# A change to a kernel

A Trainium2 kernel in Tile for eight cores. Each change is traced through the code before it is run; then its result is given, and at the end why.

## The inputs

From the reference program:

~~~python
D_MODEL = 1024
BATCH = 1
SEQ = 512
DEPTH = 1
CHUNK = 64
EPS = 1e-6
D_MIX = D_MODEL
ATT_HEADS = 8
ATT_KV_HEADS = 2
ATT_HEAD_DIM = 64
ATT_REP = ATT_HEADS // ATT_KV_HEADS
WINDOW = 128
WIN_CHUNKS = WINDOW // CHUNK
ATT_WIDTH = ATT_HEADS * ATT_HEAD_DIM
KV_WIDTH = ATT_KV_HEADS * ATT_HEAD_DIM
SGU_WIDTH = D_MIX - ATT_WIDTH
SGU_GROUPS = 4
SGU_GROUP_DIM = SGU_WIDTH // SGU_GROUPS
SGU_LEN = 128
IN_WIDTH = ATT_WIDTH + 2 * KV_WIDTH + 2 * SGU_WIDTH
PEER_HEADS = 8
N_KEYS = 128
N_EXPERTS = N_KEYS * N_KEYS
PEER_TOPK = 16
D_KEY = 256
D_HALF = D_KEY // 2
PEER_TOKEN_BLOCK = 128
kernel_name = "hybrid_swa_sink_gmlp_peer_block"
_drawn_inputs = setup_float32
def setup_float32(seed: int = 0) -> dict:
    key = jax.random.key(0)
    ks = jax.random.split(key, 20)
    D = D_MODEL
    nrm = lambda k, shape, s: jax.random.normal(k, shape, jnp.float32) * s
    gain = lambda k: 1.0 + nrm(k, (DEPTH, D), 0.05)
    return {
        "x": nrm(ks[0], (BATCH, SEQ, D), 1.0),
        "c": nrm(ks[1], (BATCH, D), 1.0),
        "w_ada": nrm(ks[2], (DEPTH, D, 6 * D), 0.5 * D ** -0.5),
        "b_ada": nrm(ks[3], (DEPTH, 6 * D), 0.01),
        "g_pre_mix": gain(ks[4]),
        "g_post_mix": gain(ks[5]),
        "g_pre_ffn": gain(ks[6]),
        "g_post_ffn": gain(ks[7]),
        "w_in": nrm(ks[8], (DEPTH, D, IN_WIDTH), D ** -0.5),
        "attn_sinks": nrm(ks[9], (DEPTH, ATT_HEADS), 1.0),
        "sgu_norm": 1.0 + nrm(ks[10], (DEPTH, SGU_WIDTH), 0.05),
        "sgu_w": nrm(ks[11], (DEPTH, SGU_GROUPS, SGU_LEN, SGU_LEN), SGU_LEN ** -0.5),
        "sgu_b": 1.0 + nrm(ks[12], (DEPTH, SGU_GROUPS, SGU_LEN), 0.1),
        "w_out": nrm(ks[13], (DEPTH, D_MIX, D), D_MIX ** -0.5),
        "peer_query": nrm(ks[14], (DEPTH, D, PEER_HEADS * D_KEY), D ** -0.5),
        "peer_keys": nrm(ks[15], (DEPTH, PEER_HEADS, 2, N_KEYS, D_HALF), D_HALF ** -0.5),
        "peer_down": nrm(ks[16], (DEPTH, N_EXPERTS, D), D ** -0.5),
        "peer_up": nrm(ks[17], (DEPTH, N_EXPERTS, D), D ** -0.5),
    }
def setup_float32(seed=0):
    import zlib
    import numpy as np
    out = dict(_drawn_inputs(seed))
    spreads = {}
    factors = {'g_post_ffn': 4.136, 'attn_sinks': 4.288}
    for name, (base, spread) in spreads.items():
        noise = np.random.default_rng([zlib.crc32(name.encode()), seed]).standard_normal(out[name].shape)
        drawn = base * np.exp(spread * noise) if base else spread * noise
        out[name] = __import__('jax').numpy.asarray(drawn.astype(out[name].dtype))
    for name, factor in factors.items():
        out[name] = (out[name] * factor).astype(out[name].dtype)
    return out
def setup_inputs():
    return {k: jnp.asarray(v).astype(jnp.bfloat16) for k, v in setup_float32(0).items()}
~~~

## The kernel

This version passes the check below.

~~~python
import numpy as np
import ml_dtypes
from contextlib import ExitStack
import concourse.bass as bass
import concourse.tile as tile
from concourse import mybir
F32 = mybir.dt.float32
BF = mybir.dt.bfloat16
F16 = mybir.dt.float16
I32 = mybir.dt.int32
ACT = mybir.ActivationFunctionType
ALU = mybir.AluOpType
AX = mybir.AxisListType
ET = mybir.EngineType
CORES = ("core_a", "core_b", "hbm")
GROUPS = [list(range(8))]
EPS = 1e-6
MAGIC = 8388608.0
NLE = "natural_log_exp_and_others"
def input_shard_spec():
    return {
        "sgu_w": (None, None, "hbm", None),
        "sgu_b": (None, None, "hbm"),
        "peer_query": (None, None, CORES),
        "peer_keys": (None, CORES, None, None, None),
        "peer_down": (None, CORES, None),
        "peer_up": (None, CORES, None),
    }
def kernel(tc, ins, outs):
    nc = tc.nc
    out = outs[0]
    flags_np = np.zeros((8, 128, 4), np.float32)
    for r in range(8):
        flags_np[r, :, 0] = r % 2
        flags_np[r, :, 1] = -1e30 if r == 0 else 0.0
        flags_np[r, :, 2] = (r + 1) % 2
    flags_d = nc.inline_tensor(flags_np, name="flags_c")
    p_, c_, q_ = np.ogrid[:128, :4, :64]
    sel_d = nc.inline_tensor((q_ == p_ % 16 * 4 + c_).astype(ml_dtypes.bfloat16).reshape(128, 256), name="sel_c")
    blk_np = np.zeros((128, 192), np.float32)
    blk_np[:, 0:128] = np.arange(128)[:, None] // 8 == np.arange(128)[None] // 8
    blk_np[0:64, 128:192] = np.arange(64)[:, None] // 4 == np.arange(64)[None] // 4
    blk_d = nc.inline_tensor(blk_np, name="blk_c")
    sy, sc, gp, ve, te = nc.sync, nc.scalar, nc.gpsimd, nc.vector, nc.tensor
    pid = gp.partition_id()
    spid = sy.partition_id()
    with ExitStack() as stack:
        cst = stack.enter_context(tc.tile_pool(name="cst", bufs=1))
        psum = stack.enter_context(tc.tile_pool(name="psum", bufs=8, space=bass.MemoryType.PSUM))
        stack.enter_context(tc.manual_schedule(engines={ET.PE, ET.DVE, ET.Activation, ET.Pool, ET.SP}))
        def ps(name, dt=F32):
            return psum.tile([128, 512 if dt == F32 else 1024], dt, tag="ps", name=name)
        def T(pool, name, shape, dt, **kw):
            return pool.tile(shape, dt, name=name, **kw)
        downT = T(cst, "downT", [128, 8, 2048], BF)
        wq = T(cst, "wq", [128, 8, 256], BF)
        keysT = T(cst, "keysT", [128, 2, 128], BF)
        HK = (3, 5)
        hall = [T(cst, f"hall{hf}", [128, 8, HK[hf], 64], BF) for hf in range(2)]
        lall = T(cst, "lall", [128, 8, 8, 64], BF)
        ident = T(cst, "ident", [128, 128], F32)
        identb = T(cst, "identb", [128, 128], BF)
        ident16 = T(cst, "ident16", [128, 128], F16)
        iotab = T(cst, "iotab", [128, 128], BF)
        iotai = T(cst, "iotai", [128, 128], I32)
        selb = T(cst, "selb", [128, 4, 64], BF)
        blk = T(cst, "blk", [128, 192], F32)
        onesf = T(cst, "onesf", [128, 128], F32)
        onesb = T(cst, "onesb", [128, 128], BF)
        epsT = T(cst, "epsT", [128, 1], F32)
        flags = T(cst, "flags", [128, 4], F32)
        modall = T(cst, "modall", [128, 48], F32)
        modc = T(cst, "modc", [128, 48], F32)
        pc = T(cst, "pc", [128, 84], F32)
        scr = T(cst, "scr", [1, 8], F32)
        scrb = T(cst, "scrb", [1, 8], BF)
        gg2 = T(cst, "gg2", [128, 8], F32)
        x1T = T(cst, "x1T", [128, 8, 64], F32)
        h2h = [T(cst, f"h2h{hf}", [128, HK[hf], 64], BF) for hf in range(2)]
        h2l = T(cst, "h2l", [128, 8, 64], BF)
        x1f = T(cst, "x1f", [128, 3, 128], F32)
        ggf = T(cst, "ggf", [128, 128], F32)
        ggl = T(cst, "ggl", [64, 256], F32)
        fs = ExitStack()
        fr = fs.enter_context(tc.tile_pool(name="front", bufs=1))
        xt = T(fr, "xt", [128, 1024], BF)
        crow = T(fr, "crow", [8, 128], BF)
        prow = T(fr, "prow", [84, 128], BF)
        ADA = ((0, 3), (24, 2), (40, 1))
        w_ada = [T(cst if e == 2 else fr, f"w_ada{e}", [128, 8, n * 128], BF) for e, (_, n) in enumerate(ADA)]
        wi_sv = T(fr, "wi_sv", [128, 8, 512], BF)
        wi_su = T(fr, "wi_su", [128, 8, 512], BF)
        wi_qkv = T(fr, "wi_qkv", [128, 8, 768], BF)
        w_out = T(fr, "w_out", [128, 8, 1024], BF)
        keysn = T(cst, "keysn", [128, 2, 128], BF)
        modl = [T(cst if e == 2 else fr, f"modl{e}", [128, n], F32) for e, (_, n) in enumerate(ADA)]
        col = lambda ap: ap.rearrange("(k p) -> k p", p=128)
        wa = ins["w_ada"][0].rearrange("(k p) n -> p k n", p=128)
        wi = ins["w_in"][0].rearrange("(k p) n -> p k n", p=128)
        wo = ins["w_out"][0]
        def load_ada(e):
            c0, n = ADA[e]
            for k0 in (0, 4):
                sy.dma_start(out=w_ada[e][:, k0:k0 + 4, :],
                             in_=wa[:, k0:k0 + 4, bass.ds(spid * (n * 128) + c0 * 128, n * 128)])
        def load_wi(w, k0, k1, c0, c1):
            sy.dma_start(out=w[:, k0:k1, :], in_=wi[:, k0:k1, c0:c1])
        load_wi(wi_sv, 0, 4, 1280, 1792)
        wsn = T(fr, "wsn", [64, 4, 128], BF)
        wsr = T(fr, "wsr", [64, 4, 128], BF)
        sgw = ins["sgu_w"][0].rearrange("g i j -> i g j")
        sy.dma_start(out=wsr[:], in_=sgw)
        load_ada(0)
        load_wi(wi_sv, 4, 8, 1280, 1792)
        sy.dma_start(out=flags[:], in_=flags_d[bass.ds(spid, 1), :, :].rearrange("o p f -> (o p) f"))
        gains = ("g_pre_mix", "g_post_mix", "g_pre_ffn", "g_post_ffn")
        for i in (0, 1):
            sy.dma_start(out=prow[i * 8:i * 8 + 8, :], in_=col(ins[gains[i]][0]))
        load_wi(wi_qkv, 0, 3, 0, 768)
        dns = []
        def load_down(*parts):
            for i in parts:
                if i % 2 == 0:
                    dns.append(T(cst, f"dn{i // 2}", [128, 2, 1024], BF, tag="dn", bufs=5))
                sy.dma_start(out=dns[i // 2][:, i % 2, :], in_=ins["peer_down"][0, i * 128:i * 128 + 128, :])
        sc.dma_start(out=crow[:], in_=col(ins["c"][0]))
        sc.dma_start(out=prow[36:84, :], in_=col(ins["b_ada"][0]))
        sc.dma_start(out=prow[32:36, :], in_=col(ins["sgu_norm"][0]))
        for i in (2, 3):
            sc.dma_start(out=prow[i * 8:i * 8 + 8, :], in_=col(ins[gains[i]][0]))
        gp.dma_start(out=xt[64:128, :], in_=ins["x"][0, bass.ds(pid * 64, 64), :])
        gp.dma_start(out=xt[0:64, :], in_=ins["x"][0, bass.ds(((pid + 7) % 8) * 64, 64), :])
        gp.iota(iotai[:], [[1, 128]], base=0, channel_multiplier=0)
        iotap = T(fr, "iotap", [128, 1], I32)
        gp.iota(iotap[:], [[1, 1]], base=0, channel_multiplier=1)
        bB = T(fr, "bB", [128, 4, 64], F32)
        brow = T(fr, "brow", [1, 4, 64], BF)
        gp.dma_start(out=brow[:], in_=ins["sgu_b"][0:1])
        sinkb = T(fr, "sinkb", [128, 4], BF)
        for b in range(2):
            gp.dma_start(out=sinkb[64 * b:64 * b + 64, :],
                         in_=ins["attn_sinks"][0:1, 4 * b:4 * b + 4].broadcast_to([64, 4]))
        qbd = T(fr, "qbd", [128, 4, 128], F16)
        gp.memset(qbd[:], 0.0)
        mrow = T(fr, "mrow", [1, 4, 128], BF)
        gp.memset(mrow[:], 0.0)
        ve.memset(onesf[:], 1.0)
        ve.memset(onesb[:], 1.0)
        ve.memset(epsT[:], EPS)
        junk = T(fr, "junk", [128, 512], BF)
        ve.memset(junk[:], 0.0)
        sc.preload_act_table_set(NLE)
        def warm(n):
            pj = ps("pj")
            for _ in range(n):
                te.matmul(pj[:], onesb[:], junk[:], start=True, stop=True)
        iotf = T(fr, "iotf", [128, 129], F32)
        ve.tensor_copy(iotf[:, 0:128], iotai[:])
        ve.tensor_copy(iotf[:, 128:129], iotap[:])
        ve.tensor_scalar(ident[:], iotf[:, 0:128], iotf[:, 128:129], None, ALU.is_equal)
        ve.tensor_copy(identb[:], ident[:])
        pp = ps("pp", BF)
        warm(6)
        te.transpose(pp[:, 0:8], crow[:], identb[0:8, 0:8])
        ccol = T(fr, "ccol", [128, 8], F32)
        ve.tensor_copy(ccol[:], pp[:, 0:8])
        warm(10)
        cs = T(fr, "cs", [128, 4, 8], F32)
        cb = T(cst, "cb", [128, 8, 2], BF)
        sc.activation(cs[:, 0], ccol[:], ACT.Exp, scale=-1.0)
        ve.tensor_scalar(cs[:, 1], cs[:, 0], 1.0, None, ALU.add)
        ve.reciprocal(cs[:, 2], cs[:, 1])
        ve.tensor_tensor(cs[:, 3], cs[:, 2], ccol[:], ALU.mult)
        ve.tensor_copy(cb[:, :, 0], cs[:, 3])
        ve.tensor_tensor(cb[:, :, 1], cs[:, 3], cb[:, :, 0], ALU.subtract)
        ve.tensor_copy(ident16[:], ident[:])
        ve.tensor_copy(iotab[:], iotai[:])
        def mod_local(e):
            n = ADA[e][1]
            pm = ps("pm")
            pm3 = pm[:, 0:2 * n].rearrange("p (j e) -> p j e", e=2)
            for j in range(n):
                for k in range(8):
                    te.matmul(pm3[:, j, :], w_ada[e][:, k, j * 128:j * 128 + 128], cb[:, k, :],
                              start=(k == 0), stop=(k == 7))
            return pm3
        def mod_send(e, pm3):
            c0, n = ADA[e]
            ve.tensor_reduce(modl[e][:], pm3[:], AX.X, ALU.add)
            if e < 2:
                sy.dma_start(out=scr[:, e:e + 1], in_=modl[e][0:1, 0:1])
            dst = modall[:, c0:c0 + 8 * n].rearrange("p (r j) -> p r j", r=8)
            with tc.collective(replica_groups=GROUPS, shared_outs=[dst], sems=1, stream=f"mod{e}") as cc:
                inc = cc.remote_dma_broadcast_einops(dst, modl[e][:], remote_sem=cc.sems[0],
                                                     repeat="R p f -> S p R f")
                cc.wait_inc(cc.sems[0], inc, acquire=[dst])
        def mod_add(e):
            c0, n = ADA[e]
            s = slice(c0, c0 + 8 * n)
            ve.tensor_tensor(modc[:, s], modall[:, s], pc[:, 36 + c0:36 + c0 + 8 * n], ALU.add)
        ssx = T(fr, "ssx", [128, 4], F32)
        sqj = T(fr, "sqj", [128, 1024], BF)
        sc.activation(sqj[:], xt[:], ACT.Square, accum_out=ssx[:, 0:1])
        sc.activation(ssx[:, 1:2], ssx[:, 0:1], ACT.Ln, scale=1.0 / 1024, bias=epsT[:])
        sc.activation(ssx[:, 2:3], ssx[:, 1:2], ACT.Exp, scale=-0.5)
        pxT = ps("pxT", BF)
        pxT3 = pxT[:].rearrange("p (k t) -> p k t", k=8)
        for k in range(8):
            te.transpose(pxT3[:, k, :], xt[:, k * 128:k * 128 + 128], identb[:])
        pm0 = mod_local(0)
        dg = T(fr, "dg", [128, 128], F32)
        ve.tensor_scalar(dg[:], ident[:], ssx[:, 2:3], None, ALU.mult)
        mod_send(0, pm0)
        load_wi(wi_qkv, 3, 6, 0, 768)
        load_wi(wi_qkv, 6, 8, 0, 768)
        sy.dma_start(out=wi_su[:], in_=wi[:, :, 768:1280])
        load_ada(1)
        for n0, n1 in ((0, 512), (512, 768), (768, 1024)):
            sy.dma_start(out=w_out[:, 4:8, n0:n1], in_=wo[512:1024, n0:n1].rearrange("(g p) n -> p g n", p=128))
            for b in range(2):
                sy.dma_start(out=w_out[64 * b:64 * b + 64, 0:4, n0:n1],
                             in_=wo[256 * b:256 * b + 256, n0:n1].rearrange("(i c) n -> c i n", c=64))
        prs = ps("prs")
        te.matmul(prs[:, 0:128], onesf[:], dg[:], start=True, stop=True)
        pp2 = ps("pp2", BF)
        te.transpose(pp2[:, 0:84], prow[:], identb[0:84, 0:84])
        sc.copy(pc[:], pp2[:, 0:84])
        rsB = T(fr, "rsB", [128, 128], F32)
        ve.tensor_copy(rsB[:], prs[:, 0:128])
        xnT = T(fr, "xnT", [128, 8, 128], F32)
        ve.tensor_tensor(xnT[:], pxT3[:], rsB[:].unsqueeze(1).broadcast_to([128, 8, 128]), ALU.mult)
        sc.preload_act_table(ACT.Gelu)
        warm(6)
        mod_add(0)
        gs1 = T(fr, "gs1", [128, 8], F32)
        ve.scalar_tensor_tensor(gs1[:], modc[:, 8:16], 1.0, pc[:, 0:8], ALU.add, ALU.mult)
        gg1 = T(fr, "gg1", [128, 8], F32)
        gs2 = T(fr, "gs2", [128, 8], F32)
        sh2 = modc[:, 24:32]
        h1 = T(fr, "h1", [128, 8, 128], F16)
        for k in range(8):
            if k in (2, 5, 7):
                sc.activation(h1[:, k, :], xnT[:, k, :], ACT.Identity, bias=modc[:, k:k + 1], scale=gs1[:, k:k + 1])
            else:
                ve.tensor_scalar(h1[:, k, :], xnT[:, k, :], gs1[:, k:k + 1], modc[:, k:k + 1], ALU.mult, ALU.add)
        xT = T(fr, "xT", [128, 8, 64], F32)
        sc.copy(xT[:], pxT3[:, :, 64:128])
        sqx = T(fr, "sqx", [128, 8, 64], BF)
        sc.activation(sqx[:], xT[:], ACT.Square)
        ve.tensor_tensor(gg1[:], modc[:, 16:24], pc[:, 8:16], ALU.mult)
        ve.tensor_scalar(wsn[:], wsr[:], flags[0:64, 0:1], None, ALU.mult)
        ve.scalar_tensor_tensor(wsn[:, :, 64:128], wsr[:, :, 0:64], flags[0:64, 2:3], wsn[:, :, 64:128],
                                ALU.mult, ALU.add)
        ve.tensor_scalar(mrow[:, :, 0:64], mrow[:, :, 64:128], flags[0:1, 1:2], None, ALU.add)
        sink = T(fr, "sink", [128, 4], F32)
        ve.tensor_copy(sink[:], sinkb[:])
        nsink = T(fr, "nsink", [128, 4], F32)
        ve.tensor_scalar(nsink[:], sinkb[:], -1.0, None, ALU.mult)
        def proj_tok(dst, w):
            for k in range(8):
                te.matmul(dst, h1[:, k, :], w(k), start=(k == 0), stop=(k == 7))
        def proj_col(dst, w, t0):
            for k in range(8):
                te.matmul(dst, w(k), h1[:, k, t0:128], start=(k == 0), stop=(k == 7))
        state = {"i": 0}
        pds = {}
        def dtrans(n):
            for _ in range(n):
                i1 = state["i"]
                if i1 >= 16:
                    return
                state["i"] += 1
                pd = pds[i1] = ps("pd", BF)
                for k in range(8):
                    te.transpose(pd[:, k * 128:k * 128 + 128], dns[i1 // 2][:, i1 % 2, k * 128:k * 128 + 128],
                                 identb[:])
        def dcopy(i1, eng):
            dst = downT[:, :, i1 * 128:i1 * 128 + 128]
            src = pds.pop(i1)[:].rearrange("p (k e) -> p k e", k=8)
            if eng is sc:
                sc.copy(dst, src)
            else:
                ve.tensor_copy(dst, src)
        psv = ps("psv")
        proj_tok(psv[:], lambda k: wi_sv[:, k, :])
        gv = T(fr, "gv", [128, 512], F32)
        sc.activation(gv[:], psv[:], ACT.Gelu)
        sc.preload_act_table_set(NLE)
        pws = ps("pws", BF)
        for g in range(4):
            te.transpose(pws[:, g * 64:g * 64 + 64], wsn[:, g, :], identb[0:64, 0:64])
        pb = ps("pb")
        te.matmul(pb[:, 0:256], onesb[0:1, :], brow[:].rearrange("p g t -> p (g t)"), start=True, stop=True)
        wsT = T(fr, "wsT", [128, 4, 64], BF)
        ve.tensor_copy(wsT[:], pws[:, 0:256].rearrange("p (g i) -> p g i", g=4))
        wqp = T(fr, "wqp", [128, 8, 4, 2, 64], BF)
        KS = ((0, 6), (6, 8))
        for k0, k1 in KS:
            for i in range(4):
                ve.tensor_copy(wqp[:, k0:k1, i], wi_qkv[:, k0:k1, 0:512].rearrange(
                    "p k (b i c) -> p k i b c", b=2, i=4)[:, :, i])
        pk, pv = ps("pk"), ps("pv")
        pqs = [ps("pq") for _ in range(4)]
        for k0, k1 in KS:
            for k in range(k0, k1):
                te.matmul(pk[:, 0:128], wi_qkv[:, k, 512:640], h1[:, k, :], start=(k == 0), stop=(k == 7))
            for k in range(k0, k1):
                te.matmul(pv[:, 0:128], h1[:, k, :], wi_qkv[:, k, 640:768], start=(k == 0), stop=(k == 7))
            for i in range(4):
                for k in range(k0, k1):
                    te.matmul(pqs[i][:, 0:64], wqp[:, k, i].rearrange("p b c -> p (b c)"), h1[:, k, 64:128],
                              start=(k == 0), stop=(k == 7))
        kT = T(fr, "kT", [128, 128], F16)
        sc.copy(kT[:], pk[:, 0:128])
        for i in range(4):
            for b in range(2):
                r = slice(64 * b, 64 * b + 64)
                ve.tensor_scalar(qbd[r, i, r], pqs[i][r, 0:64], 0.125, None, ALU.mult)
        vv = T(fr, "vv", [128, 128], F16)
        sc.copy(vv[:], pv[:, 0:128])
        sc.copy(bB[:], pb[:, 0:256].rearrange("p (g t) -> p g t", g=4))
        st = T(fr, "st", [128, 12], F32)
        ve.bn_stats(st[:, 0:6], gv[:])
        ve.bn_aggr(st[:, 6:8], st[:, 0:6])
        sc.activation(st[:, 8:9], st[:, 7:8], ACT.Ln, bias=epsT[:])
        sc.activation(st[:, 9:10], st[:, 8:9], ACT.Exp, scale=-0.5)
        pS = ps("pS")
        pS3 = pS[:].rearrange("p (i k) -> p i k", i=4)
        for i in range(4):
            te.matmul(pS3[:, i, :], onesb[0:1, :], mrow[:, i, :], start=True, stop=False)
            te.matmul(pS3[:, i, :], qbd[:, i, :], kT[:], start=False, stop=True)
        am = T(fr, "am", [128, 8, 4], F32)
        ve.tensor_reduce(am[:, 0, :], pS3[:], AX.X, ALU.max)
        ve.scalar_tensor_tensor(am[:, 2, :], am[:, 0, :], -1.0, nsink[:], ALU.mult, ALU.min)
        ve.tensor_tensor(am[:, 4, :], sink[:], am[:, 2, :], ALU.add)
        vn = T(fr, "vn", [128, 512], F16)
        ve.tensor_scalar(vn[:], gv[:], st[:, 6:7], st[:, 9:10], ALU.subtract, ALU.mult)
        psu = ps("psu")
        psu3 = psu[:, 0:256].rearrange("p (g t) -> p g t", g=4)
        for g in range(4):
            proj_col(psu3[:, g, :], lambda k: wi_su[:, k, g * 128:g * 128 + 128], 64)
        pmx = ps("pmx")
        for g in range(4):
            te.matmul(pmx[:, g * 64:g * 64 + 64], vn[:, g * 128:g * 128 + 128], wsT[:, g, :], start=True, stop=True)
        pm1 = mod_local(1)
        px3 = ps("px3")
        for k in range(8):
            te.matmul(px3[:, 0:64], onesb[:], sqx[:, k, :], start=(k == 0), stop=(k == 7))
        warm(4)
        pe = T(fr, "pe", [128, 4, 128], F16)
        for i in range(4):
            sc.activation(pe[:, i, :], pS3[:, i, :], ACT.Exp, bias=am[:, 2, i:i + 1], accum_out=am[:, 3, i:i + 1])
        sc.activation(am[:, 5, :], am[:, 4, :], ACT.Exp)
        sc.preload_act_table(ACT.Gelu)
        mixed = T(fr, "mixed", [128, 4, 64], F32)
        for g in range(4):
            ve.scalar_tensor_tensor(mixed[:, g, :], pmx[:, g * 64:g * 64 + 64], pc[:, 32 + g:33 + g],
                                    bB[:, g, :], ALU.mult, ALU.add)
        mod_send(1, pm1)
        ch = ExitStack()
        cch = ch.enter_context(tc.collective(replica_groups=GROUPS, sems=3, stream="h2",
                                             shared_outs=[hall[0][:], hall[1][:], lall[:]]))
        load_down(*range(9))
        s3 = T(fr, "s3", [128, 64], F32)
        ve.tensor_copy(s3[:], px3[:, 0:64])
        ve.tensor_tensor(am[:, 6, :], am[:, 3, :], am[:, 5, :], ALU.add)
        ve.reciprocal(am[:, 7, :], am[:, 6, :])
        pn = T(fr, "pn", [128, 4, 128], F16)
        for i in range(4):
            ve.tensor_scalar(pn[:, i, :], pe[:, i, :], am[:, 7, i:i + 1], None, ALU.mult)
        uT = T(fr, "uT", [128, 4, 64], F32)
        sc.activation(uT[:], psu3[:], ACT.Gelu)
        sc.preload_act_table_set(NLE)
        pPT = ps("pPT", F16)
        for i in range(4):
            te.transpose(pPT[:, i * 128:i * 128 + 128], pn[:, i, :], ident16[:])
        warm(2)
        cat = T(fr, "cat", [128, 8, 64], F16)
        PT = T(fr, "PT", [128, 2, 4, 64], F16)
        ve.tensor_copy(PT[:].rearrange("p b i q -> p i b q"),
                       pPT[:, 0:512].rearrange("p (i b q) -> p i b q", i=4, b=2))
        ve.tensor_tensor(cat[:, 4:8, :], mixed[:], uT[:], ALU.mult)
        pO = ps("pO")
        for b in range(2):
            r = slice(64 * b, 64 * b + 64)
            te.matmul(pO[r, 0:256], vv[:, r], PT[:, b].rearrange("p i q -> p (i q)"), start=True, stop=True)
        warm(1)
        ve.tensor_copy(cat[:, 0:4, :], pO[:, 0:256].rearrange("p (i q) -> p i q", i=4))
        bc8 = lambda ap: ap.unsqueeze(2).broadcast_to([128, ap.shape[1], 64])
        bct = lambda ap, n: ap.unsqueeze(1).broadcast_to([128, n, 64])
        H = (slice(0, HK[0]), slice(HK[0], 8))
        rst = T(fr, "rst", [128, 6, 64], F32)
        comb = T(fr, "comb", [128, 8, 3, 64], BF)
        mixg = T(fr, "mixg", [128, 8, 64], F32)
        mg2 = T(fr, "mg2", [128, 8, 64], F32)
        xg2 = T(fr, "xg2", [128, 8, 64], F32)
        tmp = T(fr, "tmp", [128, 8, 64], F32)
        tmp2 = T(fr, "tmp2", [128, 8, 64], F32)
        h2 = T(fr, "h2", [128, 8, 64], F32)
        gxT = T(fr, "gxT", [128, 8, 64], F32)
        gp.tensor_tensor(gxT[:], xT[:], bc8(gg1[:]), ALU.mult)
        pss1 = ps("pss1")
        for n0, n1 in ((0, 4), (4, 6), (6, 8)):
            pmix = ps("pmix")
            for n in range(n0, n1):
                for m in range(8):
                    te.matmul(pmix[:, (n - n0) * 64:(n - n0) * 64 + 64], w_out[:, m, n * 128:n * 128 + 128],
                              cat[:, m, :], start=(m == 0), stop=(m == 7))
            pmix3 = pmix[:, 0:(n1 - n0) * 64].rearrange("p (n t) -> p n t", t=64)
            h = slice(n0, n1)
            ve.tensor_tensor(mixg[:, h], pmix3[:], bc8(gg1[:, h]), ALU.mult)
            ve.tensor_tensor(comb[:, h, 2, :], pmix3[:], gxT[:, h], ALU.mult)
            sc.activation(comb[:, h, 1, :], mixg[:, h], ACT.Square)
            sc.activation(comb[:, h, 0, :], pmix3[:], ACT.Square)
        for k in range(8):
            te.matmul(pss1[:, 0:192], onesb[:], comb[:, k].rearrange("p v t -> p (v t)"), start=(k == 0), stop=(k == 7))
        mod_add(1)
        ve.scalar_tensor_tensor(gs2[:], modc[:, 32:40], 1.0, pc[:, 16:24], ALU.add, ALU.mult)
        for hf in range(2):
            gp.tensor_tensor(xg2[:, H[hf]], xT[:, H[hf]], bc8(gs2[:, H[hf]]), ALU.mult)
        ve.tensor_tensor(mg2[:, H[0]], mixg[:, H[0]], bc8(gs2[:, H[0]]), ALU.mult)
        gp.tensor_tensor(mg2[:, H[1]], mixg[:, H[1]], bc8(gs2[:, H[1]]), ALU.mult)
        r1 = rst[:, 0, :]
        r2 = rst[:, 1, :]
        sc.activation(r1, pss1[:, 0:64], ACT.Ln, scale=1.0 / 1024, bias=epsT[:])
        sc.activation(r1, r1, ACT.Exp, scale=-0.5)
        dtrans(2)
        dcopy(0, sc)
        dtrans(7)
        ve.tensor_tensor(rst[:, 2, :], r1, pss1[:, 64:128], ALU.mult)
        ve.scalar_tensor_tensor(rst[:, 3, :], pss1[:, 128:192], 2.0, rst[:, 2, :], ALU.mult, ALU.add)
        ve.tensor_tensor(rst[:, 4, :], rst[:, 3, :], r1, ALU.mult)
        ve.tensor_tensor(rst[:, 5, :], rst[:, 4, :], s3[:], ALU.add)
        sc.activation(r2, rst[:, 5, :], ACT.Ln, scale=1.0 / 1024, bias=epsT[:])
        sc.activation(r2, r2, ACT.Exp, scale=-0.5)
        for i1 in range(1, 9):
            dcopy(i1, sc)
        def gather(dst, src, i):
            inc = cch.remote_dma_broadcast_einops(
                dst[:].rearrange("p r k t -> p r (k t)"), src.rearrange("p k t -> p (k t)"),
                remote_sem=cch.sems[i], repeat="R p f -> S p R f")
            cch.wait_inc(cch.sems[i], inc, acquire=[dst[:]])
        for hf in range(2):
            h = H[hf]
            ve.tensor_tensor(tmp[:, h], mg2[:, h], bct(r1, HK[hf]), ALU.mult)
            ve.tensor_tensor(tmp[:, h], tmp[:, h], xg2[:, h], ALU.add)
            ve.tensor_tensor(tmp2[:, h], tmp[:, h], bct(r2, HK[hf]), ALU.mult)
            ve.tensor_tensor(h2h[hf][:], tmp2[:, h], bc8(sh2[:, h]), ALU.add)
            gather(hall[hf], h2h[hf][:], hf)
            if hf == 0:
                sy.dma_start(out=scrb[:, 2:3], in_=h2h[0][0:1, 0, 0:1])
                load_down(9)
        sy.dma_start(out=scrb[:, 0:1], in_=h2h[1][0:1, 0, 0:1])
        sy.dma_start(out=keysn[:], in_=ins["peer_keys"][0, 0].rearrange("q n d -> n q d"))
        sy.dma_start(out=wq[:], in_=ins["peer_query"][0].rearrange("(k p) n -> p k n", p=128))
        for hf in range(2):
            ve.tensor_tensor(h2[:, H[hf]], tmp2[:, H[hf]], bc8(sh2[:, H[hf]]), ALU.add)
            ve.tensor_tensor(h2l[:, H[hf]], h2[:, H[hf]], h2h[hf][:], ALU.subtract)
        gather(lall, h2l[:], 2)
        ch.close()
        sy.dma_start(out=scrb[:, 1:2], in_=lall[0:1, 0, 0, 0:1])
        load_ada(2)
        load_down(*range(10, 16))
        for hf in range(2):
            h = H[hf]
            ve.tensor_tensor(tmp[:, h], mixg[:, h], bct(r1, HK[hf]), ALU.mult)
            ve.tensor_tensor(x1T[:, h], tmp[:, h], xT[:, h], ALU.add)
        x1p = T(cst, "x1p", [128, 4, 16, 8], F32)
        ve.tensor_copy(x1p[:].rearrange("p m j c -> p c m j"), x1T[:].rearrange("p c (m j) -> p c m j", m=4))
        fs.close()
        bk = stack.enter_context(tc.tile_pool(name="back", bufs=1))
        up = T(bk, "up", [128, 16, 1024], BF)
        ga = T(bk, "ga", [128, 16, 512], BF)
        for hh in range(4):
            sy.dma_start(out=up[:, hh * 4:hh * 4 + 4, :],
                         in_=ins["peer_up"][0, hh * 512:hh * 512 + 512, :].rearrange("(a p) d -> p a d", p=128))
        sy.dma_start(out=selb[:], in_=sel_d[:, :].rearrange("p (c q) -> p c q", c=4))
        sy.dma_start(out=blk[:], in_=blk_d[:, :])
        def a_part(pa, i1, hf):
            for k in range(HK[hf]):
                te.matmul(pa[:].rearrange("p (r t) -> p r t", r=8),
                          downT[:, hf * HK[0] + k, i1 * 128:i1 * 128 + 128], hall[hf][:, :, k, :],
                          start=(hf == 0 and k == 0), stop=(hf == 1 and k == HK[1] - 1))
        pas = []
        def a_tile(i1):
            pa = pas[i1] if i1 < len(pas) else ps("pa")
            if i1 >= len(pas):
                a_part(pa, i1, 0)
            a_part(pa, i1, 1)
            sc.activation(ga[:, i1, :], pa[:], ACT.Gelu)
        sc.preload_act_table(ACT.Gelu)
        pas += [ps("pa") for _ in range(4)]
        for i1 in range(4):
            a_part(pas[i1], i1, 0)
        for i1 in range(3):
            a_part(pas[i1], i1, 1)
            sc.activation(ga[:, i1, :], pas[i1][:], ACT.Gelu)
        pkt = ps("pkt", BF)
        for j in range(2):
            te.transpose(pkt[:, j * 128:j * 128 + 128], keysn[:, j, :], identb[:])
        ve.tensor_copy(keysT[:], pkt[:, 0:256].rearrange("p (a n) -> p a n", a=2))
        def a_next(i1):
            nxt = state["i"]
            dtrans(1)
            a_tile(i1)
            if nxt < 16:
                dcopy(nxt, sc)
        qh = T(bk, "qh", [128, 2, 512], BF)
        ql = T(bk, "ql", [128, 2, 512], BF)
        pqs = [ps("pqq") for _ in range(2)]
        for e, hf in ((0, 0), (0, 1), (1, 0), (1, 1)):
            for k in range(8):
                hx = lall[:, :, k, :] if e else (hall[0][:, :, k, :] if k < HK[0] else hall[1][:, :, k - HK[0], :])
                te.matmul(pqs[hf][:].rearrange("p (r t) -> p r t", r=8), wq[:, k, hf * 128:hf * 128 + 128],
                          hx, start=(e == 0 and k == 0), stop=(e == 1 and k == 7))
        for hf in range(2):
            sc.copy(qh[:, hf, :], pqs[hf][:])
            ve.tensor_tensor(ql[:, hf, :], pqs[hf][:], qh[:, hf, :], ALU.subtract)
        sp = T(bk, "sp", [128, 4, 2, 128], F32, tag="act", bufs=2)
        L = T(bk, "L", [128, 2, 4, 2, 16], F32)
        sp2 = T(bk, "sp2", [128, 4, 2, 128], F32, tag="act", bufs=2)
        for hf in range(2):
            if hf:
                a_next(3)
            pss = ps("pss")
            for tt in range(4):
                for e, q in enumerate((qh, ql)):
                    te.matmul(pss[:, tt * 128:tt * 128 + 128], q[:, hf, tt * 128:tt * 128 + 128], keysT[:, hf, :],
                              start=(e == 0), stop=(e == 1))
            ve.scalar_tensor_tensor(sp[:, :, hf, :].bitcast(I32),
                                    pss[:].rearrange("p (l n) -> p l n", l=4).bitcast(I32), -128,
                                    iotai[:].unsqueeze(1).broadcast_to([128, 4, 128]),
                                    ALU.bitwise_and, ALU.bitwise_or)
            for tt in range(4):
                ve.max(L[:, 0, tt, hf, 0:8], sp[:, tt, hf, :])
            for tt in range(4):
                ve.match_replace(sp2[:, tt, hf, :], L[:, 0, tt, hf, 0:8], sp[:, tt, hf, :], -3e38)
            for tt in range(4):
                ve.max(L[:, 0, tt, hf, 8:16], sp2[:, tt, hf, :])
        li = T(bk, "li", [128, 4, 2, 16], I32)
        ve.tensor_scalar(li[:], L[:, 0].bitcast(I32), 127, None, ALU.bitwise_and)
        ve.tensor_scalar(L[:, 1, :, 0, :], li[:, :, 0, :], 128.0, None, ALU.mult)
        ve.tensor_scalar(L[:, 1, :, 1, :], li[:, :, 1, :], 1.0, None, ALU.add)
        cnd = T(bk, "cnd", [128, 2, 4, 50], F32)
        C8 = cnd[:].rearrange("p v h c -> p (v h) c")
        L8 = L[:].rearrange("p v h f r -> p (v h) f r")
        off = 0
        for a, nb in ((0, 16), (1, 8), (2, 5), (3, 4), (4, 3)):
            ve.tensor_tensor(C8[:, :, off:off + nb], L8[:, :, 1, 0:nb],
                             L8[:, :, 0, a:a + 1].broadcast_to([128, 8, nb]), ALU.add)
            off += nb
        ve.tensor_tensor(C8[:, :, off:off + 6].rearrange("p c (a b) -> p c a b", b=2),
                         L8[:, :, 1, 0:2].unsqueeze(2).broadcast_to([128, 8, 3, 2]),
                         L8[:, :, 0, 5:8].unsqueeze(3).broadcast_to([128, 8, 3, 2]), ALU.add)
        off += 6
        ve.tensor_tensor(C8[:, :, off:off + 8], L8[:, :, 0, 8:16],
                         L8[:, :, 1, 0:1].broadcast_to([128, 8, 8]), ALU.add)
        b50 = lambda ap: ap.broadcast_to([128, 4, 50])
        dlt = T(bk, "dlt", [128, 4, 50], F32)
        ve.tensor_tensor(dlt[:], cnd[:, 0], b50(cnd[:, 0, :, 0:1]), ALU.subtract)
        px1 = ps("px1")
        for m in range(3):
            te.transpose(px1[:, m * 128:m * 128 + 128], x1p[:, m].rearrange("p j c -> p (j c)"), ident[:])
        sc.copy(x1f[:], px1[:, 0:384].rearrange("p (m d) -> p m d", m=3))
        a_next(4)
        sc.preload_act_table_set(NLE)
        ex = T(bk, "ex", [128, 4, 50], F32)
        sc.activation(ex[:], dlt[:], ACT.Exp)
        sc.preload_act_table(ACT.Gelu)
        top = T(bk, "top", [128, 4, 16], F32)
        cr = T(bk, "cr", [128, 4, 50], F32)
        for h in range(4):
            ve.max(top[:, h, 0:8], cnd[:, 0, h, :])
        for h in range(4):
            ve.match_replace(cr[:, h, :], top[:, h, 0:8], cnd[:, 0, h, :], -3e38)
        for h in range(4):
            ve.max(top[:, h, 8:16], cr[:, h, :])
        msk = T(bk, "msk", [128, 4, 50], F32)
        ve.tensor_tensor(msk[:], cnd[:, 0], b50(top[:, :, 15:16]), ALU.is_ge)
        mcode = T(bk, "mcode", [128, 4, 50], F32)
        ve.tensor_tensor(mcode[:], msk[:], cnd[:, 1], ALU.mult)
        emx = T(bk, "emx", [128, 4, 50], F32)
        ve.tensor_tensor(emx[:], msk[:], ex[:], ALU.mult)
        Z = T(bk, "Z", [128, 2, 4], F32)
        ve.tensor_reduce(Z[:, 0, :], emx[:], AX.X, ALU.add)
        key = T(bk, "key", [128, 4, 50], F32)
        kr = T(bk, "kr", [128, 4, 50], F32)
        ve.scalar_tensor_tensor(key[:], emx[:], 31.0 / 32, mcode[:], ALU.mult, ALU.add)
        ve.tensor_scalar(key[:], key[:], 1.0 / 64, None, ALU.add)
        K = T(bk, "K", [128, 4, 16], F32)
        ve.reciprocal(Z[:, 1, :], Z[:, 0, :])
        for h in range(4):
            ve.max(K[:, h, 0:8], key[:, h, :])
        for h in range(4):
            ve.match_replace(kr[:, h, :], K[:, h, 0:8], key[:, h, :], -1.0)
        for h in range(4):
            ve.max(K[:, h, 8:16], kr[:, h, :])
        ci = T(bk, "ci", [128, 4, 16], F32)
        g0 = T(bk, "g0", [128, 4, 16], F32)
        cint = T(bk, "cint", [128, 3, 4, 16], I32)
        sel3 = T(bk, "sel3", [128, 4, 3, 16], BF)
        ve.tensor_scalar(ci[:], K[:], MAGIC - 0.5, -MAGIC, ALU.add, ALU.add)
        ve.tensor_tensor(g0[:], K[:], ci[:], ALU.subtract)
        ve.tensor_scalar(cint[:, 0], ci[:], -1.0, None, ALU.add)
        ve.tensor_scalar(g0[:], g0[:], -1.0 / 64, 32.0 / 31, ALU.add, ALU.mult)
        ve.tensor_scalar(cint[:, 1], cint[:, 0], 7, None, ALU.logical_shift_right)
        ve.tensor_scalar(cint[:, 2], cint[:, 0], 127, None, ALU.bitwise_and)
        ve.tensor_tensor(sel3[:, :, 2, :], g0[:], Z[:, 1, :].unsqueeze(2).broadcast_to([128, 4, 16]), ALU.mult)
        ve.tensor_copy(sel3[:, :, 0:2, :].rearrange("p t v j -> p v t j"), cint[:, 1:3])
        a_next(5)
        a_next(6)
        a_next(7)
        a_next(8)
        pT = ps("pT")
        for tt in range(4):
            te.matmul(pT[0:48, tt * 128:tt * 128 + 128], sel3[:, tt].rearrange("p v j -> p (v j)"), identb[:],
                      start=True, stop=True)
        pks = T(bk, "pks", [48, 512], BF)
        ve.tensor_copy(pks[:], pT[0:48, :])
        pkr = T(bk, "pkr", [128, 3, 64], BF)
        with tc.collective(replica_groups=GROUPS, shared_outs=[pkr[:]], sems=1, stream="pk") as cc:
            inc = cc.remote_dma_broadcast_einops(pkr[:], pks[:], remote_sem=cc.sems[0],
                                                 rearrange="R (v j) (S t) -> S (R j) v t", sizes={"j": 16})
            cc.wait_inc(cc.sems[0], inc, acquire=[pkr[:]])
        grecv = []
        iota16 = T(bk, "iota16", [128, 128, 16], BF)
        gp.tensor_copy(iota16[:], iotab[:].unsqueeze(2).broadcast_to([128, 128, 16]))
        ohs = {}
        def hots(m):
            o2 = T(cst, f"o2_{m}", [128, 128, 16], BF, tag="dn", bufs=5)
            o1 = T(cst, f"o1_{m}", [128, 128, 16], BF, tag="dn", bufs=5)
            pick = lambda v: pkr[:, v, m * 16:m * 16 + 16].unsqueeze(1).broadcast_to([128, 128, 16])
            ve.tensor_tensor(o2[:], iota16[:], pick(1), ALU.is_equal)
            ve.tensor_tensor(o1[:], iota16[:], pick(0), ALU.is_equal)
            ve.tensor_tensor(o1[:], o1[:], pick(2), ALU.mult)
            ohs[m] = (o1, o2)
        def gates(m):
            gs = T(bk, f"gs{m}", [128, 128, 16], BF, tag="gs", bufs=2)
            gr = T(bk, f"gr{m}", [128, 8, 16, 16], BF)
            for t4 in range(4):
                pg = ps("pg")
                o1, o2 = ohs[m]
                for tt in range(4):
                    t = t4 * 4 + tt
                    te.matmul(pg[:, tt * 128:tt * 128 + 128], o2[:, :, t], o1[:, :, t], start=True, stop=True)
                sc.copy(gs[:, :, t4 * 4:t4 * 4 + 4].rearrange("p i t -> p t i"),
                        pg[:].rearrange("p (t i) -> p t i", t=4))
            with tc.collective(replica_groups=GROUPS, shared_outs=[gr[:]], sems=1, stream=f"g{m}") as cc:
                inc = cc.remote_dma_broadcast_einops(
                    gr[:].rearrange("p r i t -> p r (i t)"), gs[:].rearrange("p (s i) t -> p s (i t)", s=8),
                    remote_sem=cc.sems[0], rearrange="R p S f -> S p R f")
                cc.wait_inc(cc.sems[0], inc, acquire=[gr[:]])
            grecv.append(gr)
        yrecvs = []
        def acts(m):
            act = T(bk, f"act{m}", [128, 16, 8, 16], BF, tag="act", bufs=2)
            for i0, i2 in ((0, 12), (12, 16)) if m == 0 else ((0, 16),):
                ve.tensor_tensor(
                    act[:, i0:i2], ga[:, i0:i2].rearrange("p i (r t) -> p i r t", r=8)[:, :, :, m * 16:m * 16 + 16],
                    grecv[m][:, :, i0:i2].rearrange("p r i t -> p i r t"), ALU.mult)
            return act
        def y_tile(m, act, n0, n1, ysend, mid, eng=sc):
            py = ps("py")
            for i1 in range(16):
                te.matmul(py[:, 0:n1 - n0], act[:, i1].rearrange("p r t -> p (r t)"), up[:, i1, n0:n1],
                          start=(i1 == 0), stop=(i1 == 15))
                if i1 in mid:
                    mid[i1]()
            if eng is sc:
                sc.copy(ysend[:, n0:n1], py[:, 0:n1 - n0])
            else:
                ve.tensor_copy(ysend[:, n0:n1], py[:, 0:n1 - n0])
        def y_send(m, ysend, n0, n1):
            if m < 3:
                dst, src, pat = yrecvs[m][:], ysend[:], "R (S j) (c n) -> S (j c) R n"
            else:
                dst, src, pat = yrecvs[m][:, n0:n1], ysend[:, n0:n1], "R (S j) n -> S (R j) n"
            if m < 3:
                with tc.collective(replica_groups=GROUPS, shared_outs=[dst], sems=1, stream=f"y{m}") as cc:
                    inc = cc.remote_dma_broadcast_einops(dst, src, remote_sem=cc.sems[0], rearrange=pat, sizes={"c": 8})
                    cc.wait_inc(cc.sems[0], inc, acquire=[dst])
            else:
                cc, sem = lay["cc"], lay["cc"].sems[n0 > 0]
                inc = cc.remote_dma_broadcast_einops(dst, src, remote_sem=sem, rearrange=pat)
                cc.wait_inc(sem, inc, acquire=[dst])
        fsd = {}
        lay = {}
        def late():
            pxl = lay["x"] = ps("pxl")
            pgl = ps("pgl")
            for h in range(2):
                for dst, src in ((pgl, gge[:]), (pxl, x1p[:, 3])):
                    src4 = src.rearrange("p j (c h) -> p h j c", h=2)[:, h]
                    tmpc = T(bk, f"tc{h}{len(lay)}", [128, 64], F32, tag="tc", bufs=4)
                    lay[(h, len(lay))] = tmpc
                    ve.tensor_copy(tmpc[:].rearrange("p (j c) -> p j c", j=16), src4)
                    te.transpose(dst[0:64, h * 128:h * 128 + 128], tmpc[:], ident[:])
            sc.copy(ggl[:], pgl[0:64, 0:256])
        def final_a(m):
            yrecv = yrecvs[m]
            fsm = T(bk, f"fsm{m}", [128, 4], F32)
            if m < 3:
                yo = T(bk, f"yo{m}", [128, 128], F32, tag="yo", bufs=1)[:]
                ve.tensor_reduce(yo, yrecv[:].rearrange("p r n -> p n r"), AX.X, ALU.add)
                np_, gf = 128, ggf
            else:
                yo = ps("po")[0:64, 0:256]
                for c in range(4):
                    te.matmul(yo, selb[:, c, :], yrecv[:, c * 256:c * 256 + 256], start=(c == 0), stop=(c == 3))
                    if c == 2:
                        late()
                np_, gf = 64, ggl
            w = yo.shape[1]
            ysq = T(bk, f"ysq{m}", [np_, w], F32, tag=f"ysq{np_}", bufs=1)
            sc.activation(ysq[:], yo, ACT.Square, accum_out=fsm[0:np_, 0:1])
            fy = T(bk, f"fy{m}", [np_, w], F32, tag=f"fy{np_}", bufs=1)
            ve.tensor_tensor(fy[:], yo, gf[:], ALU.mult)
            fsd[m] = (fsm, fy)
        def final_b(m):
            fsm, fy = fsd[m]
            nb = 8 if m < 3 else 4
            n, w = 16 * nb, 1024 // nb
            pss_ = ps("pss_")
            te.matmul(pss_[0:n, 0:1], blk[0:n, 0:128] if m < 3 else blk[0:64, 128:192], fsm[0:n, 0:1],
                      start=True, stop=True)
            sc.activation(fsm[0:n, 1:2], pss_[0:n, 0:1], ACT.Ln, scale=1.0 / 1024, bias=epsT[0:n, :])
            sc.activation(fsm[0:n, 2:3], fsm[0:n, 1:2], ACT.Exp, scale=-0.5)
            fin = T(bk, f"fin{m}", [n, w], BF, tag=f"fin{n}", bufs=2 if m < 3 else 1)
            ve.scalar_tensor_tensor(fin[:], fy[:], fsm[0:n, 2:3], x1f[:, m, :] if m < 3 else lay["x"][0:64, 0:256],
                                    ALU.mult, ALU.add)
            dst = out[0].rearrange("(r m j) (c d) -> m (j c) r d", m=4, j=16, c=nb)[m]
            if m < 3:
                fall = T(bk, f"fall{m}", [128, 8, 128], BF, tag="fall", bufs=2)
                with tc.collective(replica_groups=GROUPS, shared_outs=[fall[:]], sems=1, stream=f"f{m}") as cc:
                    inc = cc.remote_dma_broadcast_einops(fall[:], fin[:], remote_sem=cc.sems[0],
                                                         repeat="R p n -> S p R n")
                    cc.wait_inc(cc.sems[0], inc, acquire=[fall[:]])
                sy.dma_start(out=dst, in_=fall[:])
            else:
                cc, fall = lay["cc"], lay["fall"]
                for i in range(2):
                    s = slice(32 * i, 32 * i + 32)
                    inc = cc.remote_dma_broadcast_einops(fall[s], fin[s], remote_sem=cc.sems[2 + i],
                                                         repeat="R p n -> S p R n")
                    cc.wait_inc(cc.sems[2 + i], inc, acquire=[fall[s]])
                for i in range(2):
                    s = slice(32 * i, 32 * i + 32)
                    sy.dma_start(out=dst[s], in_=fall[s])
                lay["block"].close()
        hots(0)
        pm2 = mod_local(2)
        a_next(9)
        a_next(10)
        hots(1)
        mod_send(2, pm2)
        a_next(11)
        gates(0)
        hots(2)
        a_next(12)
        a_next(13)
        gates(1)
        hots(3)
        a_next(14)
        gates(2)
        a_next(15)
        act = acts(0)
        sc.preload_act_table_set(NLE)
        nxt = None
        for m in range(4):
            ysend = T(bk, f"ysend{m}", [128, 1024], BF, tag="ysend", bufs=2)
            yrecvs.append(T(bk, f"yrecv{m}", [128, 1024] if m == 3 else [128, 8, 128], BF, tag="yrecv", bufs=2))
            if m < 3:
                nxt = acts(m + 1)
            if m == 0:
                mod_add(2)
                ve.tensor_tensor(gg2[:], modc[:, 40:48], pc[:, 24:32], ALU.mult)
                gge = T(cst, "gge", [128, 16, 8], F32)
                ve.tensor_copy(gge[:], gg2[:].unsqueeze(1).broadcast_to([128, 16, 8]))
            mid = {11: lambda: final_a(m - 1), 15: lambda: final_b(m - 1)} if m else {}
            y_tile(m, act, 0, 512, ysend, mid)
            if m == 0:
                gates(3)
                pgg = ps("pgg")
                te.transpose(pgg[:, 0:128], gge[:].rearrange("p j c -> p (j c)"), ident[:])
                sc.copy(ggf[:], pgg[:, 0:128])
            if m < 3:
                y_tile(m, act, 512, 1024, ysend, {})
                y_send(m, ysend, 0, 1024)
            else:
                lay["fall"] = T(bk, "fall3", [128, 8, 256], BF, tag="gs", bufs=2)
                lay["block"] = ExitStack()
                lay["cc"] = lay["block"].enter_context(tc.collective(
                    replica_groups=GROUPS, sems=4, stream="end",
                    shared_outs=[yrecvs[3][:], lay["fall"][0:64]]))
                y_tile(m, act, 512, 768, ysend, {})
                y_send(m, ysend, 0, 768)
                y_tile(m, act, 768, 896, ysend, {}, ve)
                y_tile(m, act, 896, 1024, ysend, {})
                y_send(m, ysend, 768, 1024)
            act = nxt
        final_a(3)
        final_b(3)
~~~

## The check

Each version is built for the chip and then run in the instruction-level simulator with its race detector on. The run must end, and the outputs must be finite and agree with the reference within bounds. A version can fail by a data race, a semaphore race, a deadlock, NaN or inf, wrong values, a read of memory that it has not written, or a refusal by the build. The simulator fills memory that was never written with NaN and refuses most reads of bytes that still belong to an earlier tile. Tile gives a tile its slot at its first write; tiles of one tag take their slots in the order in which the code first writes them, while other ready work may be reordered; a deadlock over slots is found when the kernel is built.

## Change 1, to the kernel above

~~~diff
--- before.py
+++ after.py
@@ -7,6 +7,7 @@
 F32 = mybir.dt.float32
 BF = mybir.dt.bfloat16
 F16 = mybir.dt.float16
+F32R = mybir.dt.float32r
 I32 = mybir.dt.int32
 ACT = mybir.ActivationFunctionType
 ALU = mybir.AluOpType
@@ -469,13 +470,7 @@
         ve.tensor_copy(x1p[:].rearrange("p m j c -> p c m j"), x1T[:].rearrange("p c (m j) -> p c m j", m=4))
         fs.close()
         bk = stack.enter_context(tc.tile_pool(name="back", bufs=1))
-        up = T(bk, "up", [128, 16, 1024], BF)
         ga = T(bk, "ga", [128, 16, 512], BF)
-        for hh in range(4):
-            sy.dma_start(out=up[:, hh * 4:hh * 4 + 4, :],
-                         in_=ins["peer_up"][0, hh * 512:hh * 512 + 512, :].rearrange("(a p) d -> p a d", p=128))
-        sy.dma_start(out=selb[:], in_=sel_d[:, :].rearrange("p (c q) -> p c q", c=4))
-        sy.dma_start(out=blk[:], in_=blk_d[:, :])
         def a_part(pa, i1, hf):
             for k in range(HK[hf]):
                 te.matmul(pa[:].rearrange("p (r t) -> p r t", r=8),
@@ -498,21 +493,32 @@
         pkt = ps("pkt", BF)
         for j in range(2):
             te.transpose(pkt[:, j * 128:j * 128 + 128], keysn[:, j, :], identb[:])
-        ve.tensor_copy(keysT[:], pkt[:, 0:256].rearrange("p (a n) -> p a n", a=2))
         def a_next(i1):
             nxt = state["i"]
             dtrans(1)
             a_tile(i1)
             if nxt < 16:
                 dcopy(nxt, sc)
+        qin = T(bk, "qin", [128, 8, 1024], F32R, tag="up", bufs=1)
+        h2f, wqf = qin[:, :, 0:512], qin[:, :, 512:768]
+        ve.tensor_copy(wqf, wq[:])
+        for k in range(8):
+            hx = hall[0][:, :, k, :] if k < HK[0] else hall[1][:, :, k - HK[0], :]
+            ve.tensor_tensor(h2f[:, k].rearrange("p (r t) -> p r t", r=8), hx, lall[:, :, k, :], ALU.add)
+        ve.tensor_copy(keysT[:], pkt[:, 0:256].rearrange("p (a n) -> p a n", a=2))
+        a_next(3)
         qh = T(bk, "qh", [128, 2, 512], BF)
         ql = T(bk, "ql", [128, 2, 512], BF)
         pqs = [ps("pqq") for _ in range(2)]
-        for e, hf in ((0, 0), (0, 1), (1, 0), (1, 1)):
-            for k in range(8):
-                hx = lall[:, :, k, :] if e else (hall[0][:, :, k, :] if k < HK[0] else hall[1][:, :, k - HK[0], :])
-                te.matmul(pqs[hf][:].rearrange("p (r t) -> p r t", r=8), wq[:, k, hf * 128:hf * 128 + 128],
-                          hx, start=(e == 0 and k == 0), stop=(e == 1 and k == 7))
+        for k in range(8):
+            for hf in range(2):
+                te.matmul(pqs[hf][:], wqf[:, k, hf * 128:hf * 128 + 128], h2f[:, k], start=(k == 0), stop=(k == 7))
+        up = T(bk, "up", [128, 16, 1024], BF, tag="up", bufs=1)
+        for hh in range(4):
+            sy.dma_start(out=up[:, hh * 4:hh * 4 + 4, :],
+                         in_=ins["peer_up"][0, hh * 512:hh * 512 + 512, :].rearrange("(a p) d -> p a d", p=128))
+        sy.dma_start(out=selb[:], in_=sel_d[:, :].rearrange("p (c q) -> p c q", c=4))
+        sy.dma_start(out=blk[:], in_=blk_d[:, :])
         for hf in range(2):
             sc.copy(qh[:, hf, :], pqs[hf][:])
             ve.tensor_tensor(ql[:, hf, :], pqs[hf][:], qh[:, hf, :], ALU.subtract)
@@ -521,7 +527,7 @@
         sp2 = T(bk, "sp2", [128, 4, 2, 128], F32, tag="act", bufs=2)
         for hf in range(2):
             if hf:
-                a_next(3)
+                a_next(4)
             pss = ps("pss")
             for tt in range(4):
                 for e, q in enumerate((qh, ql)):
@@ -562,7 +568,7 @@
         for m in range(3):
             te.transpose(px1[:, m * 128:m * 128 + 128], x1p[:, m].rearrange("p j c -> p (j c)"), ident[:])
         sc.copy(x1f[:], px1[:, 0:384].rearrange("p (m d) -> p m d", m=3))
-        a_next(4)
+        a_next(5)
         sc.preload_act_table_set(NLE)
         ex = T(bk, "ex", [128, 4, 50], F32)
         sc.activation(ex[:], dlt[:], ACT.Exp)
@@ -607,10 +613,10 @@
         ve.tensor_scalar(cint[:, 2], cint[:, 0], 127, None, ALU.bitwise_and)
         ve.tensor_tensor(sel3[:, :, 2, :], g0[:], Z[:, 1, :].unsqueeze(2).broadcast_to([128, 4, 16]), ALU.mult)
         ve.tensor_copy(sel3[:, :, 0:2, :].rearrange("p t v j -> p v t j"), cint[:, 1:3])
-        a_next(5)
         a_next(6)
         a_next(7)
         a_next(8)
+        a_next(9)
         pT = ps("pT")
         for tt in range(4):
             te.matmul(pT[0:48, tt * 128:tt * 128 + 128], sel3[:, tt].rearrange("p v j -> p (v j)"), identb[:],
@@ -749,21 +755,20 @@
                 lay["block"].close()
         hots(0)
         pm2 = mod_local(2)
-        a_next(9)
         a_next(10)
+        a_next(11)
         hots(1)
         mod_send(2, pm2)
-        a_next(11)
+        a_next(12)
         gates(0)
         hots(2)
-        a_next(12)
         a_next(13)
         gates(1)
+        act = acts(0)
         hots(3)
         a_next(14)
         gates(2)
         a_next(15)
-        act = acts(0)
         sc.preload_act_table_set(NLE)
         nxt = None
         for m in range(4):
~~~

### Trace

1. The diff, in order.
 - `F32R = mybir.dt.float32r` is a new dtype name.
 - The `up` tile, its four loads, and the `selb` and `blk` loads leave the start of the back section.
 - The `keysT` copy moves later.
 - A new tile `qin` [128, 8, 1024] F32R takes tag "up" with bufs=1; its views are `h2f` (columns 0:512) and `wqf` (512:768). VectorE fills both, then `a_next(3)` runs.
 - The query matmuls go from two bf16 passes to one F32R pass.
 - `up` is re-created with tag "up" and its loads follow, with `selb` and `blk`.
 - The `a_next` numbers shift by one: 4 in the `hf` loop, 5 after `x1f`, 6 to 9 before `pT`.
 - In the tail: `a_next(10)`, `(11)`, then 12, 13, 14, 15. `act = acts(0)` moves from after `a_next(15)` to between `gates(1)` and `hots(3)`.

2. Space of tag "up". `qin` is 8·1024·4 = 32768 bytes per partition; `up` is 16·1024·2 = 32768. The one slot has the size that `up` had alone, so the pool does not grow.

3. Are the F32R operands legal and written? `ve.tensor_copy(wqf, wq[:])` writes [128, 8, 256] from bf16 in SBUF. Each `ve.tensor_tensor(h2f[:, k]...)` reads hall and lall in SBUF and writes 512 columns viewed as r=8, t=64. Both run on VectorE, all from partition 0, so the quadrants agree. For k=0 the source is `hall[0][:, :, 0, :]`, for k=3 `hall[1][:, :, 0, :]`, for k=7 `hall[1][:, :, 4, :]`, inside HK = (3, 5). Columns 768:1024 of `qin` are never written, and no line reads them. The sources come from the gathers, with `acquire=[dst[:]]` in each wait.

4. The query matmul: `te.matmul(pqs[hf][:], wqf[:, k, hf * 128:hf * 128 + 128], h2f[:, k], ...)`. The stationary operand is 128 columns, the moving 512, and the output 512 fp32 words, one bank. The loop interleaves hf inside k, so two groups are open at once. Could one group's start clear the other's bits? `pqs` holds two `ps("pqq")` tiles, each a full bank, and the Trainium skill's PSUM page limits the clearing by `first_mm` to the bank of the output. The groups do not meet. hi+lo is now summed in fp32 before one pass. How much precision an F32R product keeps, the Trainium skill does not say, so value drift stays a small open risk.

5. Does `up` overwrite `qin` early? `up` is first written by the sync DMA after the 16 matmuls, which are the last readers of `qin`; with bufs=1 its slot comes only when `qin` is released. Those matmuls need hall, lall, `wq` and `a_next(3)`, none of which depends on the `up` loads. The `wq` load and `load_down(*range(10, 16))` precede `up` on the sync queue. No cycle. `selb` and `blk` are read only in `final_a(3)` and `final_b`, long after.

6. The `a_next` shift. Nine blocks have been transposed before, so `state["i"]` is 9. `a_next(3)` transposes block 9, 4 block 10, 5 block 11, and 9 block 15; from `a_next(10)` on, `dtrans(1)` returns and `nxt < 16` is false. `a_tile(9)` reads block 9 of `downT`, copied back in `a_next(3)`; `a_tile(15)` reads block 15, copied in `a_next(9)`. `pas[3]` had its first part earlier, and `a_tile(3)` adds only part 1. Each of 3 to 15 occurs exactly once. The down blocks are in order.

7. PSUM slots around the moved copy. At `a_next(3)` the live tiles are `pas[3]` and `pkt`, with `pas[0..2]` freed by Gelu; `pd` has a bank. `pkt` is read by the `keysT` copy before the `pss` matmuls use `keysT`. Nothing is short here.

8. Tag "dn", bufs=5. The last dn tile is transposed in `a_next(9)`, before `hots(0)` in the text. `hots(0)` and `hots(1)` take four slots, `hots(2)` a fifth plus one freed by `gates(0)`, and `hots(3)` those freed by `gates(1)`. The slots always come free from earlier lines.

9. The moved `act = acts(0)`. Its slot in tag "act" follows `sp` and `sp2`, whose readers ended before. `grecv[0]` was appended by `gates(0)`, which precedes. What about `ga`? For m == 0 the loop is `(0, 12), (12, 16)`, and the second trip reads `ga[:, 12:16]`, columns r·64 + 0..15 for each r. The only writers are `sc.activation(ga[:, i1, :], ...)`. Before the call, 0 to 2 were written directly, then 3 to 9, 10, 11, 12 and 13 through `a_next`. Rows 14 and 15 are written by `a_next(14)` and `a_next(15)`, both now below `acts(0)`.

10. Could ordering rescue it? Dependencies follow the traced code: `acts(0)` comes first, so the later Gelu writes become write-after-read and wait for the VectorE read, rather than the other way round. No earlier line fills `ga[:, 14]` or `ga[:, 15]`; there is no memset of `ga`. `ga` is one tile of the back pool with bufs=1, opened after `fs.close()`, so its bytes there are either untouched or left over from a front tile. The second product of `acts(0)` reads them on every core.

11. Other consequences. `acts(1)` to `acts(3)` come inside the later m loop, after `a_next(15)`, so only m = 0 is hit. The bad `act0` rows 14 and 15 would go on into `y_tile(0)`, but the read itself comes first.

12. Weighing. The F32R path, the shared "up" slot and the renumbering close on their lines; F32R precision is only possible trouble. The read of `ga` rows 14 and 15 ahead of their writers is certain on every schedule. The forecast is a stop at a read of bytes not written under that tile; NaN further on would be the same fault seen later.

Verdict before the run: it reads memory that it has not written, or goes out of bounds (chance of passing: 3 in 100).

### Result

The version read memory that it had not written, or went out of bounds.

~~~text
concourse.bass_interp.WorkerFailure: Worker process crashed during simulation: 1 (exit code 1), 2 (exit code 1), 3 (exit code 1), 4 (exit code 1), 5 (exit code 1), 6 (exit code 1), 7 (exit code 1), 8 (exit code 1)
Worker 1 raised RuntimeError: Attempt to read data for sbuf tensor ga_831 (id: 109) accessed memory that's potentially conflicting with
- wi_sv_145 (line 55, id: 42)
(The other workers' errors are in this exception's `raised`, and on stderr.)
~~~

## Trying a fix

Step 9 found this fault: `acts(0)` precedes `a_next(14)` and `a_next(15)`, the writers of rows 14 and 15. The message's `ga_831` is that `ga`; `wi_sv_145` is the front tile whose bytes its unwritten rows still hold. The call must follow `a_next(15)`.

~~~diff
--- before.py
+++ after.py
@@ -765,9 +765,9 @@
         a_next(13)
         gates(1)
-        act = acts(0)
         hots(3)
         a_next(14)
         gates(2)
         a_next(15)
+        act = acts(0)
         sc.preload_act_table_set(NLE)
         nxt = None
~~~

Every row of `ga` has its Gelu write before `acts(0)`, as in the passing version, and the `act` slot still follows `sp` and `sp2`. The F32R query pass, the slot shared by `qin` and `up`, and the shifted `a_next` calls stay. Slots and memory totals do not grow. What remains is the value comparison, which the crash hid: F32R rounding could change a top-16 choice. That is a modest risk. Chance of passing: 88 in 100.

The patched version passed the check.

The run confirms the cure: every row of `ga` is written before `acts(0)` reads it, and the values agree with the F32R pass in place, which answers the forecast's doubt about the bounds. It was not run on a chip. The patch gives up the early start of `acts(0)`. Its first product reads only rows 0 to 11 and could stay early with `12:16` split off; that form was not run.

## Why change 1 failed

The rule that decides the case is stated with the check: most reads of bytes that still belong to an earlier tile are refused, and this VectorE read of `ga` is one of them. That the writers of the last rows come later is read from the code. Before the change only the call's position below `a_next(15)` protected these lines; the body of `acts` is the same. A chip would be harmed: the product would take leftover bytes in place of the activations (not run).

The trace in hindsight. The forecast was right; steps 9 and 10 decided it and hold. Step 8 leaves one slot out of its count: "`hots(3)` those freed by `gates(1)`". With five slots, `hots(0)` and `hots(1)` take four, `hots(2)` the fifth and one of the two freed by `gates(0)`. `hots(3)` needs two, and three come free for it: the other one of `gates(0)` and the two of `gates(1)`. Its finding, no shortage, stands.

The failing run already showed that the program builds, so the shared "up" slot makes no deadlock over slots. The patched version settles what step 4 left open: the outputs agree with the reference within bounds with the F32R query pass. How close they come is not printed.

To carry over. When a consumer call is moved up among a series of producer calls, list every index it reads, its last slice included, and check that each producer still comes before it in the code.
